# A change to a kernel

A Trainium2 kernel in raw Bass. Each change is traced through the code before it is run; then its result is given, and at the end why.

## The inputs

From the reference program:

~~~python
D_MODEL = 1024
BATCH = 1
SEQ = 256
DEPTH = 2
RET_HEAD_DIM = 128
RET_WIDTH = D_MODEL // 2
RET_HEADS = RET_WIDTH // RET_HEAD_DIM
HGRN_HEAD_DIM = 128
HGRN_WIDTH = D_MODEL - RET_WIDTH
HGRN_HEADS = HGRN_WIDTH // HGRN_HEAD_DIM
MIX_WIDTH = RET_WIDTH + HGRN_WIDTH
IN_WIDTHS = [RET_WIDTH] * 4 + [HGRN_WIDTH] * 5
IN_COLS = sum(IN_WIDTHS)
RET_CHUNK = 128
HGRN_CHUNK = 64
ROPE_BASE = 10000.0
N_EXPERTS = 16
CAPACITY_FACTOR = 2
EXPERT_FF = 1024
NORM_EPS = 1e-6
GRID_W = 64
CTX_LEN = 256
N_MIXERS = 2
N_POOL_GROUPS = 4
POOL_WINDOWS = (2, 4, 8, 16)
POOL_GROUP_DIM = D_MODEL // N_POOL_GROUPS
HEAD_DIM = 128
N_Q_HEADS = D_MODEL // HEAD_DIM
N_KV_HEADS = 2
Q_PER_KV = N_Q_HEADS // N_KV_HEADS
QKV_DIM = (N_Q_HEADS + 2 * N_KV_HEADS) * HEAD_DIM
ROPE_THETA = 10000.0
Q_BLOCK = 128
D_FF = 4 * D_MODEL
N_MOD = 6
EPS = 1e-6
N_POOL_LAYERS = (DEPTH + 1) // 2
N_ATTN_LAYERS = DEPTH // 2
_drawn_inputs = setup_inputs
def setup_inputs(seed=0):
    out = dict(first_inputs(seed))
    for name, value in second_inputs(seed + 1).items():
        if name != "x":
            out[name + "_2"] = value
    return out
def setup_inputs(seed=0):
    import zlib
    import numpy as np
    out = dict(_drawn_inputs(seed))
    spreads = {}
    factors = {'ret_norm_g': 3.622,
     'hgrn_norm_g': 3.33,
     'lower_bounds': 7.72,
     'norm2_g': 2.814,
     'final_norm_g': 2.946,
     'g_mix_pre_2': 3.313,
     'g_mlp_post_2': 2.847,
     'g_q_2': 8.0,
     'g_k_2': 8.0,
     'g_mix_post_2': 5.041,
     'pool_scale_2': 2.768}
    for name, (base, spread) in spreads.items():
        noise = np.random.default_rng([zlib.crc32(name.encode()), seed]).standard_normal(out[name].shape)
        drawn = base * np.exp(spread * noise) if base else spread * noise
        out[name] = __import__('jax').numpy.asarray(drawn.astype(out[name].dtype))
    for name, factor in factors.items():
        out[name] = (out[name] * factor).astype(out[name].dtype)
    return out
~~~

## The kernel

This version passes the check below. Parts that the changes do not touch are left out, as marked.

~~~python
from contextlib import ExitStack
import numpy as np
import concourse.bass as bass
from concourse import mybir
ALU = mybir.AluOpType
ACT = mybir.ActivationFunctionType
F32 = mybir.dt.float32
F32R = mybir.dt.float32r
BF16 = mybir.dt.bfloat16
U8 = mybir.dt.uint8
U32 = mybir.dt.uint32
AX = mybir.AxisListType
P = 128
D = 1024
KC = D // P
S = 256
NT = S // P
DEPTH = 2
H4 = 4
W4 = H4 * P
IN_COLS = 9 * W4
NEXP = 16
CAP = 2 * S // NEXP
FF = 1024
DFF = 4096
NMOD = 6
NQ, NKV = 8, 2
EPS = 1e-6
HEAD_SCALE = float(P) ** -0.5
WINDOWS = (2, 4, 8, 16)
GRID_W = 64
SLOT = 4096
RING1 = 6
RING2 = (2, 4)
LEVELS = (1, 2, 4, 8, 16, 32, 64)
COLS = {}
_n = 0
for _name, _w in (("norm1_g", 16), ("norm2_g", 16), ("ret_g", 8), ("hgrn_g", 8), ("lower", 8),
                  ("b_ada", 96), ("g_mix_pre", 16), ("g_mix_post", 16), ("g_mlp_pre", 16),
                  ("g_mlp_post", 16), ("c", 8), ("c_ctx", 8)):
    COLS[_name] = (_n, _n + _w)
    _n += _w
NCOLS = _n
CONSTS = {}
_n = 0
for _name, _w in (("ident", P), ("cos", NT * P), ("sin", NT * P), ("decay", H4 * 3 * P),
                  ("sel", 2), ("token", NT), ("delta", NEXP)):
    CONSTS[_name] = (_n, _n + _w)
    _n += _w
NCONST = _n
# ... lines 51 to 57 stand in the diff
SPLITS, BY_VECTOR = len(SPLIT) + 2, 5
def build_program(nc, x, cols, w_in, w_out, w_router, w_gate, w_up, w_down, final_g, ctx_x, w_ada,
                  w_pool, pool_scale, w_qkv, g_qk, w_o, w_mlp_in, w_mlp_out, consts, masks,
                  bands, rope2, out):
    es = ExitStack()
    at = [16512]
    here = {}
    def place(name, shape, dtype=F32, where=None):
        size = int(np.prod(shape[1:])) * (1 if dtype == U8 else 2 if dtype == BF16 else 4)
        offset = at[0] if where is None else here[where]
        here[name] = offset
        if where is None:
            at[0] += (size + 31) // 32 * 32
        return nc.alloc_sbuf_tensor_at(name, list(shape), dtype, offset=offset)
    ring = place("ring", [P, RING1, SLOT])
    ring_end = at[0]
    ident_all = place("consts_sb", [P, NCONST])
    col = place("cols_sb", [P, NCOLS])
    mods = place("mods", [P, DEPTH, NMOD * KC, 2])
    mod_gain = place("mod_gain", [P, DEPTH, 2, 2, KC])
    cT = place("silu_c", [P, KC, 32])
    ones = place("ones", [P, P])
    lb = place("lower_bound", [P, 3, DEPTH, H4])
    eps = place("eps", [P, 1])
    ssq = place("ssq", [P, 4])
    std = place("std", [P, 4])
    rinv = place("rinv", [P, 4])
    zeros = place("zeros", [P, P], BF16)
    mask = place("mask_sb", [P, len(LEVELS), 2, P // 2], U8)
    h = place("h", [P, NT, D])
    h_at = here["h"]
    first_at = at[0]
    xs = place("xs", [P, NT, D])
    xT = place("xT", [P, KC, S])
    r_at = at[0]
    rot = place("rot", [P, 2, NT, W4])
    RS_ = place("ret_scores", [P, NT, H4, S], where="rot")
    ret_v = place("ret_v", [P, NT, W4])
    ret_gate = place("ret_gate", [P, NT, W4])
    hg_v = place("hgrn_v", [P, NT, W4])
    hg_gate = place("hgrn_gate", [P, NT, W4])
    retT = place("retT", [P, 2, H4, S])
    kdec = place("kdec", [P, 2, H4, S], where="retT")
    hq = place("hgrn_q", [P, H4, S])
    hf = place("hgrn_f", [P, 2, H4, S])
    hk = place("hgrn_k", [P, 2, H4, S])
    hx = place("hgrn_x", [P, 2, H4, S])
    qdec = place("qdec", [P, 2, H4, P])
    rope_t = place("rope_tmp", [P, 2, W4], where="qdec")
    AD = place("hgrn_diag", [P, 2 * H4, P])
    AO = place("hgrn_off", [P, 2, H4, P])
    ada_s = place("ada_rows", [P, 512])
    rstat = place("ret_stat", [P, 3, NT, H4])
    sq = place("square", [P, NT, W4], where="qdec")
    save = at[0]
    at[0] = r_at
    wr = place("router_sb", [P, KC, NEXP])
    logit = place("logit", [P, NT, NEXP])
    aff = place("affinity", [P, NT, NEXP])
    rstats = place("router_stat", [P, NT, 4])
    affT = place("affinityT", [NEXP, 2, S])
    top = place("top_gate", [NEXP, CAP])
    topi = place("top_index", [NEXP, CAP], U32)
# ... lines 121 to 135 left out
    x4 = place("x4", [P, 2 * NT, D])
    assert at[0] >= first_at
    ys = place("y2", [P, 2 * NT, D])
    xs2 = place("xs2", [P, 2 * NT, D])
    xT2 = place("xT2", [P, KC, 2 * S])
    x_full = place("x_full", [P, KC, 2 * S])
    rows = place("gate_rows", [P, 3, D])
    rope_g = place("rope_gained", [P, 2, 2, NT, P])
    gqk = place("gqk_sb", [P, 2, P])
    gate_col = place("gate_col", [P, KC])
    soft = place("softmax_stat", [P, 4, 4])
    qst = place("q_stat", [P, 3, NT * NQ])
    kst = place("k_stat", [P, 3, 2 * NT * NKV])
    assert at[0] <= 229344, at[0]
    x_high = place("x_high", [P, KC, 2 * S], F32R, where="xT2")
    x_low = place("x_low", [P, KC, 2 * S], F32R, where="x_full")
    w_low = place("w_low", [P, RING2[1], SLOT], F32R, where="ring")
    at[0] = here["ring"] + 2 * SLOT * 4
    h_high0 = place("hid_high0", [P, 2, 4, 2 * S], F32R)
    h_low0 = place("hid_low0", [P, 2, 4, 2 * S], F32R)
    w_high = place("w_high", [P, 2, SLOT], F32R)
    assert at[0] == ring_end
    at[0] = here["xs2"]
    h_high1 = place("hid_high1", [P, 2, 4, S], F32R)
    h_low1 = place("hid_low1", [P, 2, 4, S], F32R)
    dg = place("diag", [P, KC, P], where="rope_gained")
    h_raw = place("hid_raw", [P, 2, 2 * S], where="rope_gained")
    band = place("band_sb", [P, 4, NT, S], where="x_full")
    diffT = place("diffT", [P, KC, 2 * S], where="xT2")
    qr = place("q_rot", [P, NT, D], where="y2")
    at[0] = here["y2"] + NT * D * 4
    q_tmp = place("q_tmp", [P, 2, D])
    q_sq = place("q_square", [P, NT, D], where="xs2")
    at[0] = here["xs2"]
    qT2 = place("qT2", [P, NQ, S])
    pr = place("prob", [P, 2, 2 * S])
    prT = place("probT", [P, 4, S])
    q_raw = place("q_raw", [P, NT, D], where="x_full")
    oT = place("oT", [P, NQ, S], where="x_full")
    at[0] = here["x_full"] + NT * D * 4
    kv = place("kv", [P, 2 * NT, 2, 2 * P])
    at[0] = here["consts_sb"] + 4 * CONSTS["decay"][0]
    kT2 = place("kT2", [P, NKV, 2 * S])
    rope_c = place("rope2_sb", [P, 2, NT, P])
    assert at[0] <= here["consts_sb"] + 4 * CONSTS["decay"][1]
    xs_high = place("xs_high", [P, NT, KC, P], F32R, where="xs")
    xT_low = place("xT_low", [P, KC, S], F32R, where="xT")
    mlp_parts = ((h_high0, h_low0), (h_high1, h_low1))
    psum = [es.enter_context(nc.psum_tensor(f"bank{i}", [P, 512], F32)) for i in range(8)]
    sems = {}
    def S_(name):
        if name not in sems:
            sems[name] = es.enter_context(nc.semaphore(name))
        return sems[name]
    landed = [S_(f"landed{i}") for i in range(RING1)]
    weights_used = S_("weights_used")
    bank_full = [S_(f"bank_full{i}") for i in range(8)]
    bank_free = [S_(f"bank_free{i}") for i in range(8)]
    def C(name, i=None, n=1):
        a, b = COLS[name]
        return col[:, a:b] if i is None else col[:, a + i:a + i + n]
    def K(name):
# ... lines 198 to 210 stand in the diff
        names = ([("mix", layer, n) for n in range(len(mixer_items()))]
                 + [("w_out", layer, n) for n in range(2)]
# ... lines 213 to 221 stand in the diff
            item(name, order[n % RING2[layer]], 1)
    def wait_landed(pe, name):
        slot, _, value = items[name]
        pe.wait_ge(landed[slot], value)
        return ring[:, slot, :]
    filled, frees, where_is, read_by = [0] * 8, [0] * 8, {}, {}
    def take(pe, name, bank, readers=1):
        if frees[bank]:
            pe.wait_ge(bank_free[bank], frees[bank])
        frees[bank] += readers
        read_by[name] = (bank_free[bank], frees[bank])
        where_is[name] = (bank, None, None)
        return psum[bank]
    def fill(ins, name):
        bank = where_is[name][0]
        filled[bank] += 1
        where_is[name] = (bank, bank_full[bank], filled[bank])
        ins.then_inc(bank_full[bank], 1)
    def fill_and_release(ins, name, item_name):
        where_is[name] = (where_is[name][0], weights_used, items[item_name][1] + 1)
        ins.then_inc(weights_used, 1)
    def full(eng, name):
        bank, sem, value = where_is[name]
        eng.wait_ge(sem, value)
        return psum[bank]
    def freed(eng, name):
        eng.wait_ge(*read_by[name])
    def free(ins, name):
        ins.then_inc(bank_free[where_is[name][0]], 1)
    def split_item(l, j):
        return items[("mix", l, SPLIT[j]) if j < len(SPLIT) else ("w_out", l, j - len(SPLIT))]
    def split_half(l, j, half):
        slot, part = split_item(l, j)[0], slice(half * SLOT // 2, (half + 1) * SLOT // 2)
        return (ring[:, slot, part], w_high[:, (SPLITS * l + j) % 2, part],
                w_low[:, slot, part])
    class InTurn:
        def __init__(self, eng, step_name):
            self.eng, self.step, self.mine, self.totals = eng, S_(step_name), None, {}
        def __call__(self, op):
            def run(*args, **kw):
                assert self.mine != "none", "the instruction before signals nothing"
                if self.mine:
                    self.eng.wait_ge(*self.mine)
                self.ins, self.mine = op(*args, **kw), "none"
                return self
            return run
        def then_inc(self, sem, n, value=None):
            self.ins.then_inc(sem, n)
            self.totals[id(sem)] = self.totals.get(id(sem), 0) + n
            self.mine = (sem, value or self.totals[id(sem)])
        def tick(self, _=None):
            self.then_inc(self.step, 1)
        def free(self, _, name):
            self.then_inc(read_by[name][0], 1, read_by[name][1])
    def low_item(subtract, eng, l, j):
        by = "split_by_vector" if j < BY_VECTOR else "split_by_pool"
        for half in range(2):
            eng.wait_ge(S_("mix_high_ready"), 2 * (SPLITS * l + j) + half + 1)
            whole, high, low = split_half(l, j, half)
            subtract(low, whole, high.bitcast(F32), ALU.subtract).then_inc(S_(by), 1)
    units = [(m, d) for m in LEVELS for d in range(2)] + [(P, 0), (P, 1)]
    moe_base = [items[("moe", l, 0, 0)][1] for l in range(DEPTH)]
    per_item = [16 * 4 // r for r in RING2]
    mlp_base = [items[("mlp", l, 0)][1] for l in range(DEPTH)]
# ... lines 286 to 288 left out
    def _(pe):
        mm, turn = nc.tensor.matmul, nc.tensor.transpose
        turned = [None]
        def transposes(tag, src, ready, first=4):
            for t in range(NT):
                ready(t)
                for b in range(4):
                    bank = (first + b) % 8
                    ps = take(pe, (tag, b), bank) if t == 0 else psum[bank]
                    for c in (2 * b, 2 * b + 1):
                        at_ = (c % 2) * S + t * P
                        ins = turn(ps[:, at_:at_ + P], src(t)[:, c * P:(c + 1) * P], ident)
# ... lines 301 to 317 left out
        def ada_item(layer, l_item, n, tag):
            w = wait_landed(pe, l_item).rearrange("p (c n) -> p c n", c=KC)
            if n == 0 and layer == 0:
# ... lines 321 to 327 left out
        def ada_columns(layer, n, tag):
            freed(pe, ("ada", layer, n))
# ... lines 330 to 336 left out
        for l in range(DEPTH):
# ... lines 338 to 343 left out
            def wait_split(j, c, conversion=None):
# ... lines 345 to 350 left out
                else:
                    pe.wait_ge(S_("split_by_pool"),
                               2 * ((SPLITS - BY_VECTOR) * l + j - BY_VECTOR) + c // 4 + 1)
            def split_parts(j):
                slot = split_item(l, j)[0]
                return [w.rearrange("p (c n) -> p c n", c=KC)
                        for w in (w_high[:, (SPLITS * l + j) % 2, :], w_low[:, slot, :])]
# ... lines 358 to 364 left out
            def project_rows(n, kind, t):
                it = ("mix", l, n)
                name = ("proj", l, kind, t)
                ins = rows_times(take_proj(name), t, SPLIT.index(n), 0 if (n, t) == (0, 0) else None)
# ... lines 369 to 372 left out
            def project_features(n, kind):
                it = ("mix", l, n)
                wh, wl = split_parts(SPLIT.index(n))
                for pair in range(2):
                    name = ("proj", l, kind, pair)
                    ps = take_proj(name)
                    for head in (2 * pair, 2 * pair + 1):
                        part = slice(head * P, (head + 1) * P)
                        for c in range(KC):
                            wait_split(SPLIT.index(n), c)
# ... lines 383 to 412 left out
            def hgrn_same():
                pe.wait_ge(S_("k_sum_ready"), l + 1)
                for pair in range(2):
                    freed(pe, ("proj", l, HQ, pair))
# ... lines 417 to 425 left out
            def hgrn_unit(u):
# ... lines 427 to 430 left out
                for head in range(H4):
# ... lines 432 to 436 left out
                    for t in range(NT):
                        j = 2 * head + t
                        key = (hk if m == 1 else kdec)[:, d, head, t * P:(t + 1) * P]
                        ins = mm(ps[:, j * 64:(j + 1) * 64], key,
                                 qdec[:, d, head, t * 64:(t + 1) * 64], start=True, stop=True)
                fill(ins, name)
            def ret_out():
                for head in range(H4):
                    freed(pe, ("ret_s", l, head))
                for t in range(NT):
                    freed(pe, ("proj", l, RV, t))
# ... lines 448 to 456 left out
            def hgrn_out():
                for u in range(len(units) - 4, len(units)):
                    freed(pe, ("unit", l, u))
                for t in range(NT):
                    freed(pe, ("proj", l, HI, t))
# ... lines 462 to 472 left out
            def some_units(n):
                for _ in range(n):
# ... lines 475 to 477 left out
            for n, kind in enumerate(mixer_items()):
                if kind == ADA:
                    if pending:
                        ada_columns(l, pending[0], ("ada_c", l, pending.pop()))
                    ada_item(l, ("mix", l, n), ada_n[0], ("ada", l, ada_n[0]))
                    pending.append(ada_n[0])
                    ada_n[0] += 1
                elif kind in (HQ, HFF, HFB):
                    project_features(n, kind)
                    if kind == HFF:
                        turn_ret(0)
                    elif kind == HFB:
# ... lines 490 to 498 left out
                if kind == HG:
# ... lines 500 to 503 left out
            def late_ada(n):
                if n == ADA_LATE[0]:
# ... lines 506 to 508 left out
                ada_item(l, ("late", l, n), n, ("ada", l, n))
            def late_columns(n):
                name = ("ada_c", l, "late")
                freed(pe, ("ada", l, n))
                if n == ADA_LATE[0]:
                    late_bank[0] = take(pe, name, 7)
                for j in range(4):
                    at_ = 8 * (n - ADA_EARLY) + 2 * j
                    ins = mm(late_bank[0][:, at_:at_ + 2], ada_s[:, j * P:(j + 1) * P], K("sel"),
                             start=True, stop=True)
                if n == ADA_LATE[-1]:
# ... lines 520 to 523 left out
            transposes(("mix", l), lambda t: xs[:, t, :], mix_ready)
            for t in range(NT):
                for n in range(2):
                    it = ("w_out", l, n)
                    name = ("w_out", l, n, t)
                    ins = rows_times(take(pe, name, 2 * n + t), t, len(SPLIT) + n,
# ... lines 530 to 534 left out
            late_ada(ADA_LATE[0])
# ... lines 536 to 546 left out
            late_ada(ADA_LATE[1])
# ... lines 548 to 553 left out
            for n in ADA_LATE[2:]:
                late_ada(n)
            late_columns(ADA_LATE[-1])
# ... lines 557 to 570 left out
            start_slot = items[("moe", l, 0, 0)][0]
            land = [items[("moe", l, 0, n)] for n in range(6)]
            with pe.Fori(0, NEXP) as e:
# ... lines 574 to 587 left out
                for n in range(4):
                    sl, _, value = land[n]
# ... lines 590 to 597 left out
                    ins.then_inc(weights_used, 1)
# ... lines 599 to 604 left out
                for n in range(2):
                    sl, _, value = land[4 + n]
# ... lines 607 to 614 left out
                    ins.then_inc(weights_used, 1)
# ... lines 616 to 635 left out
        def mlp(l, streams):
            T = streams * S
            tiles = streams * NT
            first = [items[("mlp", l, n)][0] for n in range(4)]
# ... lines 640 to 645 left out
            with pe.Fori(0, 4) as i:
                for b in range(2):
                    pe.wait_ge(S_("w_split"), 4 * i + (16 * l + b + 1))
                    wh, wl = parts(b, KC)
                    for j in range(4):
# ... lines 651 to 659 left out
                        else:
                            ins.then_inc(weights_used, 1)
                for b in range(2):
# ... lines 663 to 665 left out
                    for t in range(tiles):
                        for half in range(2):
# ... lines 668 to 675 left out
                            if (t, half) == (tiles - 1, 1):
                                ins.then_inc(weights_used, 1)
# ... lines 678 to 694 left out
        w = ring[:, items[("mix2", 0, 0)][0], 0:2048].rearrange("p (g k e) -> p g k e", g=4, k=2)
        for t in range(2 * NT):
            for b in range(4):
                freed(pe, (("pool_d", t // 2), b))
            for half in range(2):
# ... lines 700 to 706 left out
                if (t, half) == (2 * NT - 1, 1):
                    fill_and_release(ins, name, ("mix2", 0, 0))
# ... lines 709 to 732 left out
        for t in range(NT):
            for n in range(2):
                project(t, n, ("q", n, t), 2 + 2 * n + t, ("mix2", 1, n), t == NT - 1)
# ... lines 736 to 739 left out
        for t in range(2 * NT):
            project(t, 2, ("kv", t), 2 + t, ("mix2", 1, 2), t == 2 * NT - 1)
# ... lines 742 to 797 left out
        for t in range(NT):
            for n in range(2):
                it = ("mix2", 1, 3 + n)
# ... lines 801 to 815 left out
    def _(act):
# ... lines 817 to 823 left out
        def norm_stats(tiles, ready, src, junk, width=D, first=0):
            for t in range(tiles):
                ready(t)
                step(f(junk(t), src(t), ACT.Square, accum_out=ssq[:, first + t:first + t + 1]))
# ... lines 828 to 852 left out
        def high_item(l, j):
            slot, _, value = split_item(l, j)
            before = split_item(l, j - 2)[1] + 1 if j >= 2 else items[("mix", l, 0)][1]
            if before:
                act.wait_ge(weights_used, before)
            act.wait_ge(landed[slot], value)
            for half in range(2):
                whole, high, _ = split_half(l, j, half)
                f(high, whole, ACT.Copy).then_inc(S_("mix_high_ready"), 1)
# ... lines 862 to 878 left out
            return ready
        for l in range(DEPTH):
            norm_stats(NT, x_tile_ready(l), lambda t: h[:, t, :], lambda t: xs[:, t, :])
            high_item(l, 0)
            high_chunks(("x1", l), lambda c: C("norm1_g", KC * l + c))
            for j in (1, 2, 3):
                high_item(l, j)
            for d, kind in enumerate((HFF, HFB)):
                for pair in range(2):
                    name = ("proj", l, kind, pair)
                    ps = full(act, name)
                    part = slice(2 * pair, 2 * pair + 2)
                    z = ps[:, :].rearrange("p (a t) -> p a t", a=2)
                    step(f(hf[:, d, part, :], z, ACT.Sigmoid))
                    free(f(hk[:, d, part, :], z, ACT.Sigmoid, scale=-1.0), name)
                high_item(l, 4 + d)
                if l == 0 and d == 0:
                    expect("lower_ready")
                for head in range(H4):
                    step(f(hf[:, d, head, :], hf[:, d, head, :], ACT.Identity,
                           scale=lb[:, 1, l, head:head + 1], bias=lb[:, 0, l, head:head + 1]))
                    ins = f(hk[:, d, head, :], hk[:, d, head, :], ACT.Identity,
                            scale=lb[:, 2, l, head:head + 1])
                    if head < H4 - 1:
                        step(ins)
                ins.then_inc(S_("forget_ready"), 1)
                for pair in range(2):
                    name = ("retT", l, d, pair)
                    ps = full(act, name)
                    free(f(retT[:, d, 2 * pair:2 * pair + 2, :],
                           ps[:, :].rearrange("p (a t) -> p a t", a=2), ACT.Copy), name)
            for pair in range(2):
                name = ("proj", l, HQ, pair)
                ps = full(act, name)
                free(f(hq[:, 2 * pair:2 * pair + 2, :],
                       ps[:, :].rearrange("p (a t) -> p a t", a=2), ACT.Silu), name)
            high_item(l, 6)
            act.wait_ge(S_("masks_ready"), 1)
            for t in range(2):
                name = ("same", l, t)
                ps = full(act, name)
                free(f(AD[:, 4 * t:4 * t + 4, :], ps[:, :].rearrange("p (a t) -> p a t", a=4),
                       ACT.Copy), name)
            where = {RV: ret_v, HI: hg_v, RG: ret_gate, HG: hg_gate}
            u, ada_n = 0, 0
            for n, kind in enumerate(mixer_items()):
                if kind == ADA:
                    name = ("ada", l, ada_n)
                    ps = full(act, name)
                    free(f(ada_s[:, :], ps[:, :], ACT.Copy), name)
                    ada_n += 1
                elif kind in where:
                    for t in range(NT):
                        name = ("proj", l, kind, t)
                        ps = full(act, name)
                        func = ACT.Silu if kind in (RG, HG) else ACT.Copy
                        free(f(where[kind][:, t, :], ps[:, :], func), name)
                        for _ in range(2):
                            if units[u][0] == P:
                                name = ("unit", l, u)
                                ps = full(act, name)
                                free(f(AO[:, units[u][1], :, :],
# ... lines 941 to 950 stand in the diff
                        f(sq[:, t, :], ps[:, :], ACT.Square).then_inc(S_("ret_sq_ready"), 1)
                    for t in range(NT):
                        name = ("hgrn_o", l, t)
                        ps = full(act, name)
                        step(f(xs[:, t, W4:D], ps[:, :], ACT.Square,
                               accum_out=ssq[:, t:t + 1]))
                    f(std[:, 0:NT], ssq[:, 0:NT], ACT.Sqrt, bias=eps[:, :],
                      scale=1.0 / W4).then_inc(S_("std_ready"), 1)
                    expect("ret_sum_ready")
                    f(rstat[:, 1, :, :], rstat[:, 0, :, :], ACT.Sqrt, bias=eps[:, :],
                      scale=1.0 / P).then_inc(S_("ret_std_ready"), 1)
            def mix_gain(c):
                return C("ret_g", H4 * l + c) if c < H4 else C("hgrn_g", H4 * l + c - H4)
            high_item(l, SPLITS - 1)
            high_chunks(("mix", l), mix_gain)
            def out_ready(t):
                for n in range(2):
                    freed(act, ("w_out", l, n, t))
            def ada_row(n):
                name = ("ada", l, n)
                ps = full(act, name)
                free(f(ada_s[:, :], ps[:, :], ACT.Copy), name)
            for t in range(NT):
                norm_stats(1, lambda _, t=t: out_ready(t), lambda _, t=t: h[:, t, :],
                           lambda _, t=t: xs[:, t, :], first=t)
            ada_row(ADA_LATE[0])
            odd_chunks(("x2", l), lambda c: xT[:, c, :], lambda c: C("norm2_g", KC * l + c))
            expect("router_max_ready")
            name = ("logit", l)
            ps = full(act, name)
            for t in range(NT):
                ins = f(logit[:, t, :], ps[:, t * NEXP:(t + 1) * NEXP], ACT.Exp,
                        bias=rstats[:, t, 1:2], accum_out=rstats[:, t, 2:3])
                if t == 0:
                    step(ins)
            free(ins, name)
            for n in ADA_LATE[1:]:
                ada_row(n)
            with act.Fori(0, NEXP) as e:
                done = l * NEXP + e
                act.wait_ge(S_("gate_T_full"), done + 2)
                act.wait_ge(S_("scattered"), done + 1)
                raw(GT[:, :], psum[5][:, 0:S], ACT.Copy).then_inc(S_("gate_T_ready"), 1)
                act.wait_ge(weights_used, 6 * e + (moe_base[l] + 4))
                raw(silu_g[:, :], psum[4][:, 0:256], ACT.Silu).then_inc(S_("silu_g_ready"), 1)
                act.wait_ge(S_("hid_T_full"), done + 1)
                raw(hidT[:, :, :], psum[6][:, 0:S].rearrange("p (a b) -> p a b", a=2),
                  ACT.Copy).then_inc(S_("hid_T_ready"), 1)
                act.wait_ge(weights_used, 6 * e + (moe_base[l] + 6))
                raw(Y[:, 0:512], psum[5][:, :], ACT.Copy).then_inc(S_("y_left_ready"), 1)
        norm_stats(NT, x_tile_ready(DEPTH), lambda t: h[:, t, :], lambda t: xs2[:, t, :])
        def row_of(tag, i, row):
            for half in range(2):
                name = (tag, i, half)
                ps = full(act, name)
                free(f(rows[:, row, half * 512:(half + 1) * 512], ps[:, :], ACT.Copy), name)
        def next_rows(t):
            expect("x4_ready")
        def pre_norm(first, tiles=NT):
            norm_stats(tiles, next_rows, lambda t: x4[:, first + t, :],
                       lambda t: xs2[:, first + t, :], first=first)
        def post_norm(first, tiles=NT, ready=lambda t: expect("ys_ready")):
# ... lines 1013 to 1018 left out
        def mlp(l, T):
            base_h, base_i = hid_done[l], mlp_base[l]
            def high(i, n):
                slot, number, value = items[("mlp", l, n % 4)]
                shift = n // 4
                act.wait_ge(landed[slot], per_item[l] * (i + shift) + value)
                act.wait_ge(weights_used, 4 * (i + shift) + (number - 1))
                raw(w_high[:, n % 2, :], ring[:, slot, :],
                    ACT.Copy).then_inc(S_("w_high_ready"), 1)
            def relus(i, b, units):
                for j in units:
                    if j < 3:
                        act.wait_ge(S_("hidden_full"), 6 * i + (24 * l + 3 * b + j + 1))
                    else:
                        act.wait_ge(weights_used, 4 * i + (base_i + b + 1))
# ... lines 1034 to 1146 left out
    def _(dve):
# ... lines 1148 to 1158 left out
        def normalise(tiles, src, out, signal, first=0):
            expect("std_ready")
            step(reciprocal(rinv[:, first:first + tiles], std[:, first:first + tiles]))
            for t in range(tiles):
                ts(out(t), src(t), rinv[:, first + t:first + t + 1], None,
# ... lines 1164 to 1218 left out
        for l in range(DEPTH):
# ... lines 1220 to 1226 left out
            for i, kind in enumerate((RQ, RK)):
# ... lines 1228 to 1295 left out
            def merge(u):
# ... lines 1297 to 1303 left out
                where = mask[:, LEVELS.index(m), d, :].rearrange("p (n m) -> p n m", m=m)
# ... lines 1305 to 1315 left out
            for pair in range(2):
                freed(dve, ("proj", l, HQ, pair))
# ... lines 1318 to 1325 left out
            for kind in mixer_items()[5:]:
                if kind == ADA:
# ... lines 1328 to 1330 left out
                else:
                    for _ in range(4):
                        one_unit(u)
                        u += 1
                if kind == HG:
# ... lines 1336 to 1345 left out
                    for t in range(NT):
                        name = ("hgrn_o", l, t)
                        ps = full(dve, name)
                        freed(dve, ("proj", l, HG, t))
# ... lines 1350 to 1353 left out
                    for t in range(NT):
                        freed(dve, ("proj", l, RG, t))
# ... lines 1356 to 1363 left out
            split_chunks(("mix", l), mix_gain)
            for t in range(NT):
                for n in range(2):
                    name = ("w_out", l, n, t)
# ... lines 1368 to 1370 left out
                if t:
                    normalise(1, lambda _: h[:, t - 1, :], lambda _: xs[:, t - 1, :],
                              "xs_ready", first=t - 1)
            normalise(1, lambda _: h[:, NT - 1, :], lambda _: xs[:, NT - 1, :], "xs_ready",
                      first=NT - 1)
            ada_bias(ADA_EARLY - 1)
# ... lines 1377 to 1404 left out
            name = ("ada_c", l, "late")
            ps = full(dve, name)
            n = 4 * len(ADA_LATE)
            free(tt(mods[:, l, 4 * ADA_EARLY:4 * ADA_ALL, :],
                    ps[:, 0:2 * n].rearrange("p (a b) -> p a b", b=2),
                    C("b_ada", NMOD * KC * l + 4 * ADA_EARLY, n).unsqueeze(2)
# ... lines 1411 to 1436 left out
            with dve.Fori(0, NEXP) as e:
# ... lines 1438 to 1445 left out
                dve.wait_ge(weights_used, 6 * e + (moe_base[l] + 4))
                nc.vector.tensor_tensor(hidE[:, :], silu_g[:, :], psum[4][:, 256:512],
                   ALU.mult).then_inc(S_("hid_e_ready"), 1)
                dve.wait_ge(weights_used, 6 * e + (moe_base[l] + 6))
# ... lines 1450 to 1500 left out
        def mlp(l, streams, after):
# ... lines 1502 to 1505 left out
            def low(i, n):
                slot = items[("mlp", l, n % 4)][0]
                dve.wait_ge(S_("w_high_ready"), 4 * i + (16 * l + n + 1))
                vector.tensor_tensor(w_low[:, slot, :], ring[:, slot, :],
                                     w_high[:, n % 2, :].bitcast(F32),
                                     ALU.subtract).then_inc(S_("w_split"), 1)
            def squares(i, b, units):
                if 0 in units:
                    dve.wait_ge(weights_used, 4 * i + (base_i - 1 + b))
# ... lines 1515 to 1525 left out
            def sums(i, b, some):
                for t in some:
                    for half in range(2):
                        k = (b * tiles + t) * 2 + half
                        if (t, half) == (tiles - 1, 1):
                            dve.wait_ge(weights_used, 4 * i + (base_i + 3 + b))
# ... lines 1532 to 1681 left out
    def _(pool):
# ... lines 1683 to 1685 left out
        g.memset(zeros[:, :], 0.0).then_inc(S_("gate_T_full"), 1)
        g.memset(eps[:, :], EPS).then_inc(S_("scattered"), 1)
        g.memset(cT[:, :, :], 0.0).then_inc(S_("ones_ready"), 1)
        for l in range(DEPTH):
            low_item(turn(g.tensor_tensor), pool, l, BY_VECTOR)
            freed(pool, ("ret_s", l, H4 - 1))
            g.memset(kdec[:, :, :, :], 0.0).then_inc(S_("kdec_ready"), 1)
            for j in range(BY_VECTOR + 1, SPLITS):
                low_item(turn(g.tensor_tensor), pool, l, j)
            freed(pool, ("w_out", l, 0, 0))
            g.dma_start(wr[:, :, :], w_router[l].rearrange("(c p) e -> p c e", p=P)).then_inc(
                S_("router_landed"), 16)
        pool.wait_ge(S_("spread_ready"), 2 * DEPTH)
        g.dma_start(gfin[:, :], final_g.partition_broadcast(P)).then_inc(S_("final_g_landed"), 16)
        for b in range(4):
            freed(pool, ("moe", DEPTH - 1, b))
        g.dma_start(band[:, :, :, :].rearrange("p a b c -> p (a b c)"),
                    bands).then_inc(S_("bands_landed"), 16)
        g.dma_start(x4[:, NT:2 * NT, :],
                    ctx_x.rearrange("(t p) d -> p t d", p=P)).then_inc(S_("ctx_landed"), 16)
        g.dma_start(rows[:, 2, :], pool_scale.partition_broadcast(P)).then_inc(
            S_("pool_scale_landed"), 16)
        g.dma_start(rope_c[:, :, :, :].rearrange("p a b c -> p (a b c)"),
                    rope2).then_inc(S_("rope2_landed"), 16)
        g.dma_start(gqk[:, :, :].rearrange("p a b -> p (a b)"),
                    g_qk.partition_broadcast(P)).then_inc(S_("gqk_landed"), 16)
        tt = turn(g.tensor_tensor)
        def diagonal(l, which, s, post):
            at_ = (3 * which + 2) * KC
            tt(gate_col[:, :], mods[:, l, at_:at_ + KC, s], C(post, KC * l, KC), ALU.mult)
            turn.tick()
            tt(dg[:, :, :], ident.unsqueeze(1).broadcast_to([P, KC, P]),
               gate_col[:, :].unsqueeze(2).broadcast_to([P, KC, P]),
               ALU.mult).then_inc(S_("diag_ready"), 1)
        def clear_sums(tiles, added):
            pool.wait_ge(S_("x4_ready"), added)
            turn(g.memset)(ys[:, 0:tiles, :], 0.0).then_inc(S_("ys_cleared"), 1)
        diagonal(0, 0, 0, "g_mix_post")
        full(pool, ("rows_mix0", 0, 1))
        diagonal(0, 0, 1, "g_mix_post")
        pool.wait_ge(S_("pool_scale_landed"), 16)
        slot, _, value = items[("mix2", 0, 0)]
        pool.wait_ge(landed[slot], value)
        w = ring[:, slot, 0:2048].rearrange("p (g k e) -> p g k e", g=4, k=2)
        scale = rows[:, 2, :].rearrange("p (g e) -> p g e", g=4)
        for k in range(2):
            ins = tt(w[:, :, k, :], w[:, :, k, :], scale, ALU.mult)
            if k == 0:
                turn.tick()
        ins.then_inc(S_("pool_w_ready"), 1)
        full(pool, ("rows_mix0", 1, 1))
        diagonal(0, 1, 0, "g_mlp_post")
        full(pool, ("rows_mlp0", 0, 1))
        diagonal(0, 1, 1, "g_mlp_post")
        clear_sums(2 * NT, X4_BEFORE["mlp0"])
        pool.wait_ge(S_("q_rot_ready"), NT)
        pool.wait_ge(S_("k_rot_ready"), 2 * NT)
        diagonal(1, 0, 0, "g_mix_post")
        full(pool, ("rows_mix1", 0, 1))
        diagonal(1, 1, 0, "g_mlp_post")
        clear_sums(NT, X4_BEFORE["mlp1"])
    @block.sync
# ... lines 1748 to 1757 stand in the diff
            return [w.rearrange("(c p) n -> p c n", p=P)]
        def eight(slot_):
            return [slot_.rearrange("p (c n) -> p c n", c=KC)]
        def four(slot_):
            return [slot_.rearrange("p (c n) -> p c n", c=4)]
        for l in range(DEPTH):
            ada_n = 0
            for n, kind in enumerate(mixer_items()):
                if kind == ADA:
                    src = w_ada[l, :, ada_n * 512:(ada_n + 1) * 512]
# ... lines 1768 to 1779 stand in the diff
                    sp.wait_ge(weights_used, 6 * e + (number - RING1 + 1))
                    if n < 4:
                        dst = ring[:, slot, :].rearrange("p (k a f) -> p k a f", k=2, a=2)
                        for a, w in enumerate((w_gate, w_up)):
                            src = w[l, bass.ds(e, 1), 2 * n * P:2 * (n + 1) * P, :]
                            sp.dma_start(dst[:, :, a, :],
                                         src.rearrange("o (k p) f -> p (o k) f", p=P)).then_inc(
                                landed[slot], 16)
                    else:
                        src = w_down[l, bass.ds(e, 1), :, :].rearrange(
                            "o (g two p) d -> two p (o g) d", two=2, p=P)[n - 4]
                        sp.dma_start(ring[:, slot, :].rearrange("p (g d) -> p g d", g=4),
# ... lines 1792 to 1806 stand in the diff
                    sp.wait_ge(weights_used, 4 * i + (number - RING2[l] + 1))
                    if n < 2:
                        src = w_mlp_in[l, :, bass.ds(i * 1024 + n * 512, 512)]
                        sp.dma_start(eight(ring[:, slot, :])[0],
                                     src.rearrange("(c p) n -> p c n", p=P)).then_inc(
                            landed[slot], 16)
                    else:
                        src = w_mlp_out[l, bass.ds(i * 1024 + (n - 2) * 512, 512), :]
                        sp.dma_start(four(ring[:, slot, :])[0],
                                     src.rearrange("(c p) n -> p c n", p=P)).then_inc(
                            landed[slot], 16)
        for t in range(NT):
            sp.wait_ge(S_("x4_ready"), X4_TOTAL - NT + t + 1)
            sp.dma_start(out[t * P:(t + 1) * P, :], x4[:, t, :]).then_inc(S_("stored"), 16)
        sp.wait_ge(S_("stored"), 16 * NT)
    es.close()
X4_BEFORE = {"mlp0": 2 + 4, "mlp1": 2 + 4 + 4 + 2}
X4_TOTAL = 2 + 4 + 4 + 2 + 2
def shape_constants():
    f = np.float32
    tok = np.arange(S)
    half = P // 2
    inv = f(10000.0) ** (-np.arange(half, dtype=f) / f(half))
    ang = tok.astype(f)[:, None] * inv[None, :]
    cos = np.concatenate([np.cos(ang)] * 2, 1)
    sin = np.concatenate([-np.sin(ang), np.sin(ang)], 1)
    def by_tile(a):
        return a.reshape(NT, P, -1).transpose(1, 0, 2).reshape(P, -1)
    gamma = np.log1p(-(2.0 ** (-5.0 - np.arange(H4, dtype=f)))).astype(f)
    dist = np.abs(np.arange(3 * P)[None, :] - P - np.arange(P)[:, None]).astype(f)
    decay = np.exp(gamma[None, :, None] * dist[:, None, :]) * HEAD_SCALE
    sel = np.zeros((P, 2), f)
    for g in range(4):
        for j in range(2):
            sel[32 * g + j, j] = 1
    token = np.stack([np.arange(P) + P * t for t in range(NT)], 1)
    delta = np.zeros((P, NEXP), f)
    delta[:NEXP] = np.eye(NEXP)
    consts = np.concatenate([np.eye(P), by_tile(cos), by_tile(sin), decay.reshape(P, -1), sel,
                             token, delta], 1).astype(f)
    masks = np.zeros((P, len(LEVELS), 2, P // 2), f)
    s = np.arange(P)[:, None]
    u = np.arange(P // 2)[None, :]
    for i, m in enumerate(LEVELS):
        same = s // (2 * m) == u // m
        masks[:, i, 0] = same & (s % (2 * m) < m)
        masks[:, i, 1] = same & (s % (2 * m) >= m)
    masks = masks.reshape(P, -1)
    bands = np.zeros((len(WINDOWS), S, S), f)
    for g, w in enumerate(WINDOWS):
        lo = np.clip(tok - w // 2, 0, S)
        hi = np.clip(tok + w - w // 2, 0, S)
        for t in range(S):
            bands[g, lo[t]:hi[t], t] = f(1) / f(hi[t] - lo[t])
            bands[g, t, t] -= f(1)
    bands = bands.reshape(len(WINDOWS), NT, P, S).transpose(2, 0, 1, 3).reshape(P, -1)
    inv2 = f(10000.0) ** (-np.arange(0, half, 2, dtype=f) / f(half))
    ar = (tok // GRID_W).astype(f)[:, None] * inv2
    ac = (tok % GRID_W).astype(f)[:, None] * inv2
    cos2 = np.concatenate([np.cos(ar)] * 2 + [np.cos(ac)] * 2, 1)
    sin2 = np.concatenate([-np.sin(ar), np.sin(ar), -np.sin(ac), np.sin(ac)], 1)
    rope2 = np.concatenate([by_tile(cos2), by_tile(sin2)], 1)
    return consts, masks, np.ascontiguousarray(bands, f), np.ascontiguousarray(rope2, f)
def kernel(**inputs):
    import concourse.bacc as bacc
    from concourse.bass_utils import run_bass_kernel_spmd
    a = {k: np.asarray(v) for k, v in inputs.items()}
# ... lines 1874 to 1880 left out
    arrays = {
        "x": a["x"].reshape(S, D), "cols": cols, "w_in": a["w_in"], "w_out": a["w_out"],
        "w_router": a["w_router"], "w_gate": a["w_gate"], "w_up": a["w_up"],
        "w_down": a["w_down"], "final_g": a["final_norm_g"], "ctx_x": a["ctx_2"].reshape(S, D),
        "w_ada": a["w_ada_2"], "w_pool": a["w_pool_2"][0], "pool_scale": a["pool_scale_2"][0],
        "w_qkv": a["w_qkv_2"][0], "g_qk": np.concatenate([a["g_q_2"][0], a["g_k_2"][0]]),
        "w_o": a["w_o_2"][0], "w_mlp_in": a["w_mlp_in_2"], "w_mlp_out": a["w_mlp_out_2"],
        "consts": consts, "masks": masks, "bands": bands, "rope2": rope2,
    }
    arrays = {f"in_{k}": np.ascontiguousarray(v) for k, v in arrays.items()}
    nc = bacc.Bacc("TRN2", target_bir_lowering=False, num_devices=1)
    args = {k[3:]: nc.dram_tensor(k, v.shape, mybir.dt.from_np(v.dtype),
                                  kind="ExternalInput").ap() for k, v in arrays.items()}
# ... lines 1894 to 1897 left out
~~~

## The check

Each version is built for the chip and then run in the instruction-level simulator with its race detector on. The run must end, and the outputs must be finite and agree with the reference within bounds. A version can fail by a data race, a semaphore race, a deadlock, NaN or inf, wrong values, a read of memory that it has not written, or a refusal by the build. The simulator fills memory that was never written with NaN and refuses most reads of bytes that still belong to an earlier tile.

## Change 1, to the kernel above

~~~diff
--- before.py
+++ after.py
@@ -51,7 +51,7 @@
 RQ, RK, RV, RG, HQ, HFF, HFB, HI, HG = range(9)
 ADA = "ada"
 def mixer_items():
-    return [RQ, RK, HFF, HFB, HQ, RV, ADA, HI, ADA, ADA, RG, ADA, ADA, HG, ADA, ADA]
+    return [RQ, RK, HFF, HFB, HQ, RV, ADA, HI, ADA, ADA, RG, ADA, ADA, HG, ADA, ADA, ADA, ADA]
 ADA_EARLY, ADA_ALL = mixer_items().count(ADA), 12
 ADA_LATE = range(ADA_EARLY, ADA_ALL)
 SPLIT = [n for n, kind in enumerate(mixer_items()) if kind != ADA]
@@ -198,13 +198,15 @@
         a, b = CONSTS[name]
         return ident_all[:, a:b]
     ident = K("ident")
-    items, count = {}, [0, [0] * RING1]
+    items, free_at, count = {}, {}, [0, [0] * RING1, [0] * RING1]
     def item(name, slot, dmas):
         count[1][slot] += 16 * dmas
         items[name] = (slot, count[0], count[1][slot])
+        free_at[name] = count[2][slot]
         count[0] += 1
+        count[2][slot] = count[0]
     for layer in range(DEPTH):
-        order = ((0, 1, 2, 3), (2, 3, 0, 1))[layer]
+        order = sorted(range(4), key=lambda slot: count[2][slot])
         slots = [order[n % 4] for n in range(len(mixer_items()) + 2)]
         order = [order[(len(slots) + n) % 4] for n in range(4)] + [4, 5]
         slots += [order[n % 6] for n in range(len(ADA_LATE) + 6 * NEXP)]
@@ -213,9 +215,13 @@
                  + [("late", layer, n) for n in ADA_LATE]
                  + [("moe", layer, e, n) for e in range(NEXP) for n in range(6)])
         for name, slot in zip(names, slots):
+            if name == ("late", layer, ADA_EARLY):
+                count[2][4:6] = [count[0]] * 2
             item(name, slot, 2 if name[0] == "moe" and name[3] < 4 else 1)
     for layer in range(DEPTH):
         order = ((0, 1), (1, 0, 2, 3))[layer]
+        if layer == 1:
+            count[2][2:4] = [count[0]] * 2
         for n, name in enumerate(
                 [("mix2", layer, n) for n in range(1 if layer == 0 else 5)]
                 + [("mlp", layer, n) for n in range(16)]):
@@ -941,10 +947,11 @@
                                        ps[:, :].rearrange("p (a t) -> p a t", a=H4),
                                        ACT.Copy), name)
                             u += 1
-                if n > 5 and n + 2 in SPLIT:
-                    high_item(l, SPLIT.index(n + 2))
+                if n > 5 and n + 3 in SPLIT:
+                    high_item(l, SPLIT.index(n + 3))
+                if n == SPLIT[-1] - 1:
+                    high_item(l, SPLITS - 2)
                 if kind == HG:
-                    high_item(l, SPLITS - 2)
                     for t in range(NT):
                         name = ("ret_o", l, t)
                         ps = full(act, name)
@@ -1748,10 +1755,10 @@
     def _(sp):
         sp.dma_start(h[:, :, :], x.rearrange("(t p) d -> p t d", p=P)).then_inc(
             S_("x_landed"), 16)
-        def load(name, depth, sources, view):
-            slot, number, _ = items[name]
-            if number >= depth:
-                sp.wait_ge(weights_used, number - depth + 1)
+        def load(name, sources, view):
+            slot = items[name][0]
+            if free_at[name]:
+                sp.wait_ge(weights_used, free_at[name])
             for out_, src in zip(view(ring[:, slot, :]), sources):
                 sp.dma_start(out_, src).then_inc(landed[slot], 16)
         def chunked(w):
@@ -1768,12 +1775,12 @@
                     ada_n += 1
                 else:
                     src = w_in[l, :, kind * 512:(kind + 1) * 512]
-                load(("mix", l, n), 5 if l and n < 4 else 4, chunked(src), eight)
+                load(("mix", l, n), chunked(src), eight)
             for n in range(2):
-                load(("w_out", l, n), 4, chunked(w_out[l, :, n * 512:(n + 1) * 512]), eight)
+                load(("w_out", l, n), chunked(w_out[l, :, n * 512:(n + 1) * 512]), eight)
             for n in ADA_LATE:
-                load(("late", l, n), 5 if n == ADA_LATE[4] else 4,
-                     chunked(w_ada[l, :, n * 512:(n + 1) * 512]), eight)
+                load(("late", l, n), chunked(w_ada[l, :, n * 512:(n + 1) * 512]), eight)
+            sp.wait_ge(weights_used, items[("w_out", l, 1)][1] + 1)
             with sp.Fori(0, NEXP) as e:
                 for n in range(6):
                     slot, number, _ = items[("moe", l, 0, n)]
@@ -1792,15 +1799,13 @@
                                      src).then_inc(landed[slot], 16)
         for l in range(DEPTH):
             if l == 0:
-                load(("mix2", 0, 0), 5, [w_pool.rearrange("g (k p) e -> p (g k) e", p=P)],
+                load(("mix2", 0, 0), [w_pool.rearrange("g (k p) e -> p (g k) e", p=P)],
                      lambda s_: [s_[:, 0:2048].rearrange("p (c e) -> p c e", c=8)])
             else:
                 for n in range(3):
-                    load(("mix2", 1, n), (2, 2, 3)[n],
-                         chunked(w_qkv[:, n * 512:(n + 1) * 512]), eight)
+                    load(("mix2", 1, n), chunked(w_qkv[:, n * 512:(n + 1) * 512]), eight)
                 for n in range(2):
-                    load(("mix2", 1, 3 + n), RING2[l], chunked(w_o[:, n * 512:(n + 1) * 512]),
-                         eight)
+                    load(("mix2", 1, 3 + n), chunked(w_o[:, n * 512:(n + 1) * 512]), eight)
             with sp.Fori(0, 4) as i:
                 for n in range(4):
                     slot, number, _ = items[("mlp", l, n)]
~~~

### Trace

1. Hunks in order.
 - `mixer_items()` gains two trailing `ADA` entries: 18 entries, and `ADA_EARLY`, `ADA_LATE` and the item numbering move.
 - `free_at` and `count[2]` record per slot the `weights_used` value that frees it. The layer order becomes a sort on that.
 - At the first late item `count[2][4:6]` is raised. In the second phase `count[2][2:4]` is raised.
 - ACT's `high_item` calls move: `n + 3` in place of `n + 2`, and `high_item(l, SPLITS - 2)` runs at `n == SPLIT[-1] - 1`, no longer inside `kind == HG`.
 - `load` waits on `free_at` in place of a depth. All callers follow, and SP gets one wait before the expert loop.

2. Counts. `ADA` stands at 6, 8, 9, 11, 12, 14, 15, 16, 17: nine early, `ADA_LATE` = 9, 10, 11. `SPLIT` = 0, 1, 2, 3, 4, 5, 7, 10, 13, so `SPLITS` stays 11. Indexing `ADA_LATE[0]`, `[1]`, `[2:]` and `[-1]` still works, and the old `ADA_LATE[4]` is gone from `load`. A layer still has 20 + 3 + 96 = 119 items.

3. Layer 0 slots. The sort of four zeros gives 0, 1, 2, 3, and 20 items go to n % 4. Items 0 to 3 have `free_at` 0, item 4 has 1, item 10 (slot 2) has 7, item 13 (slot 1) has 10. `w_out` 0 is number 18, slot 2, whose previous user is item 14, so `free_at` is 15. `w_out` 1 is number 19, slot 3, `free_at` 16. Late items take slots 0, 1, 2 with 17, 18, 19. Experts take 3, 4, 5, 0, 1, 2.

4. Could an expert load overwrite `w_high`, which lies in ring slots 4 and 5? The first expert number is 23, and the loop waits for 18, 19, 20, 21, 22, 23 at e = 0. The new wait `items[("w_out", l, 1)][1] + 1` = 20 comes first, so slots 3, 4 and 5 are free of `w_out` and its halves. Slots 0, 1, 2 wait for late items done at 21, 22, 23. A middle trip e = 7 adds 42 to each value, and the last, e = 15, adds 90; both ask only that the item six earlier be finished. That closes.

5. Layer 1. After e = 15 `count[2]` is slot 3: 114, 4: 115, 5: 116, 0: 117, 1: 118, 2: 119, so the order is 3, 0, 1, 2. Numbers 119 to 122 wait for 114, 117, 118, 119. `high_item(1, 0)` waits for 119, hence `w_high` is clear of expert weights.

6. Second phase. `mix2` 0 is number 238 in slot 0, freed at 237. The first MLP item, 239 in slot 1, waits for 238, which frees slot 1. Layer 1: numbers 255 to 259 wait for 254, 255, 255, 255, 256, equal to the old depths' values. Slots 2 and 3, which hold `h_high0` and `h_low0`, are covered by the raised 255.

7. Now the moved `high_item` calls on ACT's in-order stream. j = 7 runs at the end of n = 7: it needs `weights_used` >= 6 and item 10 landed, whose load needs 7. ACT has already consumed the projections of item 7, so PE has finished item 6. j = 8 runs at the end of n = 10: it needs 8, and item 13 landed, whose load needs 10. PE has finished item 9 by then. Both are reachable.

8. j = 9 runs at the end of n = 12, since `SPLIT[-1] - 1` = 12. `split_item(0, 9)` is `("w_out", 0, 0)`. The first wait is item 10's 11, already met. The second is `act.wait_ge(landed[slot], value)` with slot 2 and value 80 (items 2, 6, 10, 14, 18). SP issues that load only after `sp.wait_ge(weights_used, 15)`, so PE must finish item 14, an `ADA` entry that follows HG (item 13). Can PE get through HG to item 14 while ACT stands at n = 12?

9. PE's side of HG. The two HG projections can go into banks that ACT freed earlier. Units 12 to 15 are issued there as well; of 16 units the last two are `(P, 0)` and `(P, 1)`, u = 14 and 15. ACT copies these two to `AO` and frees them under `units[u][0] == P`, at its own n = 13, four units per row item. `hgrn_out` begins `for u in range(len(units) - 4, len(units)): freed(pe, ("unit", l, u))`, so it waits for that ACT work.

10. Where does PE call `hgrn_out`? The call line is left out; printed lines bound it. On ACT, `kind == HG` waits for `full(act, ("hgrn_o", l, t))` before it frees any ada row of a later entry. PE's `ADA` branch, printed in full, calls `ada_columns`, which starts with `freed(pe, ("ada", layer, n))`. In the passing kernel, at n = 15, PE waits there for the row of item 14, which ACT frees only after `hgrn_o` is full. So `hgrn_out` must precede item 15, and the place printed for it in that loop is the `if kind == HG` block at n = 13, ahead of item 14's `ada_item`.

11. The cycle closes. ACT at n = 12 waits for `w_out` 0 to land. SP waits for `weights_used` 15. PE, before item 14, waits in `hgrn_out` for units 14 and 15 to be freed. Those frees are ACT's at n = 13, behind its wait. The old code did not do this: `w_out` 0 was number 16 in slot 0, needing only item 12 done, and its conversion came after the HG copies.

12. Does another path raise `weights_used` to 15? Each item adds one in PE's order; 14 are reached after HG, and the next comes from item 14 alone. Pool and DVE add nothing to it. No data is overwritten meanwhile, since everyone is waiting.

13. Weighing. Slot recycling, landed values and the expert loop hold up. The early `w_out` conversion meets a load that depends on work behind ACT's own later instructions, on every schedule, already in layer 0. The forecast is a deadlock; the only inference is the unseen call site of `hgrn_out`, which the printed waits pin down.

Verdict before the run: it deadlocks (chance of passing: 4 in 100).

### Result

The version deadlocked.

~~~text
DeadlockException: Deadlock detected!
simulate(): machine quiescent with 5 timeline(s) still parked — deadlock:
  Core 0: ACT waits for SP, SP waits for PE, PE waits for ACT.
  The program has branches, so an instruction said to be still to come may never run.
  Core 0: ACT is stuck at I-4661 (EventSemaphore, just before kernel.py:271): landed2 (Sem102) is 64 and must be >= 80. SP I-8261 (DMACopy, kernel.py:1763) would add 16, but SP is stuck at it; 11 more instructions would add to it.
  Core 0: SP is stuck at I-8261 (DMACopy, kernel.py:1763): weights_used (Sem106) is 14 and must be >= 15. PE I-1147 (Matmult, kernel.py:331) would add 1, but comes 31 instructions after I-1113, where PE is stuck; 57 more instructions would add to it.
  Core 0: PE is stuck at I-1113 (EventSemaphore, just before kernel.py:473): bank_free4 (Sem119) is 11 and must be >= 12. ACT I-4673 (Activation, kernel.py:271) would add 1, but comes 8 instructions after I-4661, where ACT is stuck; 31 more instructions would add to it.
  Core 0: PL is stuck at I-8119 (EventSemaphore, just before kernel.py:271): mix_high_ready (Sem168) is 18 and must be >= 19. ACT I-4662 (Activation, kernel.py:271) would add 1, but comes 1 instruction after I-4661, where ACT is stuck; 25 more instructions would add to it.
  Core 0: DVE is stuck at I-6185 (EventSemaphore, just before kernel.py:271): ret_sq_ready (Sem172) is 0 and must be >= 1. ACT I-4679 (Activation, kernel.py:271) would add 1, but comes 12 instructions after I-4661, where ACT is stuck; 3 more instructions would add to it.
~~~

## Trying a fix

Steps 8 to 11 found this fault: `landed2` 64 below 80 is `w_out` 0's load, `weights_used` 14 below 15 is item 14, and `bank_free4` is likely the unit release in `hgrn_out`. The conversion must follow HG's ACT work and item 14; the other moved conversions are reachable.

~~~diff
--- before.py
+++ after.py
@@ -950,5 +950,5 @@
                 if n > 5 and n + 3 in SPLIT:
                     high_item(l, SPLIT.index(n + 3))
-                if n == SPLIT[-1] - 1:
+                if n == SPLIT[-1] + 1:
                     high_item(l, SPLITS - 2)
                 if kind == HG:
~~~

At n = 14 ACT has freed the last units, emptied both outputs and copied item 14's row, so `weights_used` can reach 15 and slot 2 can load. Conversion j = 9 still lies between j = 8 and j = 10, so `mix_high_ready` keeps its count and order. Slots were recounted and close. The remaining risk is the left-out bank assignment around the two added `ADA` entries; it weighs little. Chance of passing: 86 in 100.

The patched version passed the check.

The run confirms that the ring is gone in both layers; the patched version was not run on a chip. The patch cures the fault and gives up the early `w_out` 0 conversion. "must follow HG's ACT work" is too strong: it must follow the ACT releases that PE needs before it finishes item 14. "emptied both outputs" is wrong: DVE also reads `hgrn_o`. By the printed code the line before `high_item(l, SPLITS - 1)` would serve too; that version was not run.

## Why change 1 failed

The rule comes from the code: a wait on an in-order stream must not depend on an instruction that the same stream issues later. Before the change, the last user of `w_out` 0's slot was an `ADA` item ahead of HG, and the conversion came after the HG copies. The change took away both. A chip would hang too: the Trainium skill names unsatisfiable semaphore waits as a cause of hangs. Not run there.

The trace in hindsight. The forecast of a deadlock was right. Step 8 decided it, and steps 9 to 11 closed the ring. The value 64 for landed2 is not in the trace, but it is the four loads of slot 2 before `w_out` 0. Step 10 rested on left-out lines for the `hgrn_out` call; PE's wait on a bank that a later ACT Activation would free supports it. That this Activation is a unit copy remains likely. Step 10 calls the place of the call printed, but the body of that `if kind == HG` block in PE's part is left out. Step 9 also rests on left-out lines, for the banks of the HG projections and for where PE issues units 12 to 15, so step 13 is wrong to call the call site the only inference. The question in step 12 is settled: the count stopped at 14, and the increment named is PE's own I-1147, 31 instructions on. The patched version passed with slots, waits and the other conversions as the change left them, in line with steps 3 to 7.

To carry over. When a change moves a wait for a load earlier on an in-order stream, or gives the load's slot another last user, recompute which item last used the slot, and check that this item's completion needs nothing the waiting engine issues after the wait.
